# A change to a kernel

A Trainium2 kernel in raw Bass. Each change is traced through the code before it is run; then its result is given, and at the end why.

## The inputs

From the reference program:

~~~python
D_MODEL = 1024
BATCH = 1
SEQ = 512
DEPTH = 2
HEAD_DIM = 64
PLE_DIM = 256
GRID_W = 64
ROPE_THETA = 10000.0
RMS_EPS = 1e-6
D_FF = 2816
A_HEADS = 12
A_KV_HEADS = 4
A_GROUP = A_HEADS // A_KV_HEADS
A_RADIUS = 128
B_PAIRS = ((128, 1), (512, 4), (2048, 16))
B_SLOTS = 4
B_HEADS = B_SLOTS * len(B_PAIRS)
C_HEADS = D_MODEL // HEAD_DIM
NA_KH = 8
NA_KW = 16
A_Q = A_HEADS * HEAD_DIM
A_KV = A_KV_HEADS * HEAD_DIM
B_W = B_HEADS * HEAD_DIM
AB_IN = A_Q + 2 * A_KV + 3 * B_W
AB_OUT = A_Q + B_SLOTS * HEAD_DIM
C_IN = 3 * C_HEADS * HEAD_DIM
C_OUT = C_HEADS * HEAD_DIM
N_EVEN = (DEPTH + 1) // 2
N_ODD = DEPTH // 2
NEG_INF = -1e30
DEPTH_2 = 1
NORM_EPS = 1e-6
RWKV_HEADS = 8
RWKV_HEAD = 64
RWKV_W = RWKV_HEADS * RWKV_HEAD
DECAY_LORA = 64
ICLR_LORA = 64
GATE_LORA = 128
VRES_LORA = 32
RWKV_LN_EPS = 64e-5
N_DIR = 2
RWKV_COLS = 3 * RWKV_W + N_DIR * DECAY_LORA + N_DIR * ICLR_LORA + GATE_LORA
POOL_WINDOWS = (2, 4, 8, 16)
POOL_GROUPS = len(POOL_WINDOWS)
ATT_HEADS = 8
def setup_inputs(seed=0):
    out = dict(first_inputs(seed))
    for name, value in second_inputs(seed + 1).items():
        if name != "x":
            out[name + "_2"] = value
    return out
def setup_inputs(seed=0):
    import zlib
    import numpy as np
    out = dict(_drawn_inputs(seed))
    spreads = {}
    factors = {'norm_mix': 2.787,
     'sink_a': 64.0,
     'norm_ple': 3.532,
     'rwkv_w2_2': 4.778,
     'rwkv_k_k_2': 14.415,
     'rwkv_k_a_2': 2.777,
     'rwkv_ln_w_2': 3.422,
     'rwkv_ln_b_2': 7.748,
     'q_norm_2': 8.0,
     'k_norm_2': 8.0,
     'norm_ffn_2': 3.205}
    for name, (base, spread) in spreads.items():
        noise = np.random.default_rng([zlib.crc32(name.encode()), seed]).standard_normal(out[name].shape)
        drawn = base * np.exp(spread * noise) if base else spread * noise
        out[name] = __import__('jax').numpy.asarray(drawn.astype(out[name].dtype))
    for name, factor in factors.items():
        out[name] = (out[name] * factor).astype(out[name].dtype)
    return out
~~~

## The kernel

This version passes the check below. Parts that the changes do not touch are left out, as marked.

~~~python
from contextlib import ExitStack
import numpy as np
import concourse.bass as bass
from concourse import mybir
F32 = mybir.dt.float32
F32R = mybir.dt.float32r
ALU = mybir.AluOpType
ACT = mybir.ActivationFunctionType
AX_X = mybir.AxisListType.X
P = 128
S = 512
D = 1024
KT = 8
# ... lines 14 to 57 left out
    def up(self, kind, *key, also=(), by=1):
        kind, key = SIGNALS.get(kind, kind), (kind, *key)
        n = self.raised.get(kind, 0) + by
        self.raised[kind] = n
        if self.counting:
            self.value.update({name: (kind, n) for name in (key, *also)})
        assert self.value[key] == (kind, n) or by == 16, key
        return self.sem(kind)
    def at(self, *name):
        if not name or (self.counting and name not in self.value):
            return None, 0
        kind, n = self.value[name]
        return self.sem(kind), n
class Mute:
    def then_inc(self, sem, by=1):
        return self
# ... lines 74 to 81 left out
    def wait_ge(self, sem, n):
        if sem is not None and self.passed.get(id(sem), 0) < n:
            self.passed[id(sem)] = n
            self.e.wait_ge(sem, n)
class Quiet(Lane):
    def wait_ge(self, sem, n):
        pass
# ... lines 89 to 93 left out
        before = self.freed.get(i, ())
# ... lines 95 to 109 left out
def at(w, *ix):
    return each(lambda p: p[:, ix[0], :] if len(ix) == 1 else p[:, ix[0], ix[1], :], w)
# ... lines 112 to 127 left out
class Arena:
    def __init__(self, nc, at, made=None):
        self.nc, self.at, self.made = nc, at, [] if made is None else made
    def buf(self, n, name, dtype=F32):
        self.made.append(name)
        t = self.nc.alloc_sbuf_tensor_at(f"{name}{len(self.made)}", [P, n], dtype, offset=SBUF_AT + 4 * self.at)
        self.at += -(-n // 8) * 8
        return t[:, :]
    def pair(self, name, n=512):
        return (self.buf(n, name, F32R), self.buf(n, name, F32R))
    def copy(self):
        return Arena(self.nc, self.at, self.made)
# ... lines 140 to 146 left out
def plan_memory(k):
    a = Arena(k.nc, 0)
    k.ident, k.ones, k.bones, k.rot1, k.rot2 = (a.buf(P, "const") for _ in range(5))
    k.vecs = a.buf(NVEC, "vecs")
    k.cc = a.buf(24, "cc")
    sq_area = a.copy()
    token_area = a.copy()
    k.sq, k.sqsum = [a.buf(512, "sq") for _ in range(2)], a.buf(512, "sqsum")
    k.rstd, k.rstd8, k.gains = a.buf(512, "rstd"), a.buf(512, "rstd8"), a.buf(8, "gains")
    k.eps, k.eps_q, k.eps_y, k.eps_2 = (a.buf(8, "eps")[:, 0:1] for _ in range(4))
    k.wide = [a.buf(2 * SLOT, "slot")]
    h_area = a.copy()
    k.h = [a.buf(512, "h") for _ in range(KT)]
    top = a.copy()
    k.parts = [(a.buf(SLOT, "w_hi", F32R), a.buf(SLOT, "w_lo", F32R)) for _ in range(2)]
    k.xa = [a.pair("xa") for _ in range(KT)]
    z = a.copy()
    a = z.copy()
    hid = [a.pair("hid") for _ in range(FF)]
    sgs = [a.buf(512, "sg") for _ in range(4)]
    a = z.copy()
    k.xb = [a.pair("xb") for _ in range(KT)]
    after_xb = a.copy()
    hid2 = k.xa + [a.pair("hid") for _ in range(FF - KT)]
    assert a.at <= z.at + FF * 1024
    k.ffn_x, k.ffn_hid, k.ffn_sg = [k.xa, k.xb] * 2, [hid, hid2] * 2, sgs
    a = z.copy()
# ... lines 174 to 220 left out
    first_dead = b.copy()
# ... lines 222 to 241 left out
    m.BT, m.KT = ([[m.BK[:, d, j, :, (z ^ d) * 64:(z ^ d) * 64 + 64] for j in range(4)] for d in range(2)] for z in range(2))
    assert b.at <= z.at
    early = z.copy()
    early.at += 2048
    spare = Arena(k.nc, first_dead.at - 1024, a.made)
# ... lines 247 to 249 left out
    k.parts += [(first_dead.copy().buf(SLOT, "w_hi", F32R), Arena(k.nc, first_dead.at + SLOT, a.made).buf(SLOT, "w_lo", F32R))]
    d = first_dead.copy()
    m.sq = [d.buf(512, "ysq") for _ in range(4)]
    d = first_dead.copy()
    pooled, icnt = [d.buf(512, "pooled") for _ in range(4)], d.buf(2048, "icnt")
    b = top.copy()
    b.at += 8192
    k.xs = [b.pair("xs") for _ in range(KT)]
    assert b.at <= z.at
# ... lines 259 to 262 left out
    b = early.copy()
    x.raws = [b.buf(512, "raw") for _ in range(4)]
# ... lines 265 to 271 stand in the diff
    x.rT = k.cc[:, 19:23]
    inner = b.copy()
# ... lines 274 to 276 left out
    m.yc = [b.buf(512, "yc") for _ in range(4)]
    x.att = AttentionMap(inner, 512, 3, k.sq[0])
# ... lines 279 to 294 stand in the diff
    m = k.ex = Kernel()
    b = a.copy()
    m.hn_hi, m.hn_lo = (a.buf(4096, n, F32R).rearrange("p (i f) -> p i f", i=4) for n in ("hn_hi", "hn_lo"))
    m.ys = [b.pair("ys", 1024) for _ in range(4)]
    m.G = a.buf(4096, "G", F32R).rearrange("p (h i s) -> p h i s", h=2, i=4)
    once = [Arena(k.nc, a.at - 2048, a.made).buf(2 * SLOT, "slot")]
# ... lines 301 to 304 left out
    assert a.at <= z.at
    a = z.copy()
# ... lines 307 to 311 left out
    b = a.copy()
    m.lT, m.work, m.eq, m.ones5 = (a.buf(512, n) for n in ("logitT", "topk", "eq", "onesf"))
    m.onehot = [b.buf(512, "onehot", F32R) for _ in range(4)]
    m.hn_full = a.copy().buf(4096, "hn_full").rearrange("p (i f) -> p i f", i=4)
# ... lines 316 to 324 left out
    order, first = [], {}
    def add(name, blocks, floats, split=True):
        first[name] = len(order)
        order.extend((b, floats, split) for b in blocks)
# ... lines 329 to 356 left out
        for name, pair in (("exp_gate", i), ("exp_up", i), ("exp_down", i - 1)):
# ... lines 358 to 361 left out
    k.order, k.first = weight_order(k.ins)
# ... lines 363 to 367 left out
    for b, (src, n, split) in enumerate(k.order):
# ... lines 369 to 405 left out
def vec(k, name, i=0):
    return k.vecs[:, VEC[name] + i:VEC[name] + i + 1]
def sp_weights(k, upto):
    sp, L = k.sp, k.led
    while k.brought < min(upto, len(k.order)):
        b = k.brought
        src, n, split = k.order[b]
# ... lines 413 to 420 left out
def act_weight(k, b):
    if b not in k.part_of:
        return
    act, L = k.act, k.led
    act.wait_ge(*L.at("w_in", b))
    act.wait_ge(*L.at(*k.part_of[b][1]))
    act.e.activation(part(k, b)[0], slot(k, b), ACT.Copy).then_inc(L.up("w_hi", b))
def dve_weight(k, b):
    if b not in k.part_of:
        return
    dve, L = k.dve, k.led
    hi, lo = part(k, b)
    dve.wait_ge(*L.at("w_hi", b))
    dve.e.tensor_tensor(lo, slot(k, b), hi.bitcast(F32), ALU.subtract).then_inc(L.up("w_lo", b))
def pe_norm(k, nm):
    pe, L = k.pe, k.led
# ... lines 437 to 441 left out
    pool, L = k.pool, k.led
# ... lines 443 to 447 left out
def act_norm(k, nm, i, gain=None, x=None, free=()):
    act, L = k.act, k.led
# ... lines 450 to 455 left out
    if gain:
        act.wait_ge(*L.at(*free))
        act.e.activation(x[i][0], k.h[i], ACT.Copy, scale=vec(k, gain, i)).then_inc(L.up("x_hi", nm, i))
def dve_norm(k, nm, i, gain, x):
    dve, L = k.dve, k.led
    dve.wait_ge(*L.at("x_hi", nm, i))
    dve.e.scalar_tensor_tensor(out=x[i][1], in0=k.h[i], scalar=vec(k, gain, i), in1=x[i][0].bitcast(F32), op0=ALU.mult,
                               op1=ALU.subtract).then_inc(L.up("x_lo", nm, i))
def act_root(k, nm, free=()):
    act, L = k.act, k.led
# ... lines 466 to 470 left out
    dve, L = k.dve, k.led
# ... lines 472 to 474 left out
    pe, e, L = k.pe, k.pe.e, k.led
# ... lines 476 to 488 left out
        up, freed = k.banks.take(("up", f, m), ("up_scaled", f, m))
# ... lines 490 to 507 left out
    act, e, L = k.act, k.act.e, k.led
# ... lines 509 to 525 left out
    dve, e, L = k.dve, k.dve.e, k.led
# ... lines 527 to 538 left out
        e.tensor_tensor(u, k.banks.of("up", f, m)[:, :], k.rstd, ALU.mult).then_inc(L.up("up_scaled", f, m))
# ... lines 540 to 553 left out
    pe, e, L = k.pe, k.pe.e, k.led
# ... lines 555 to 573 left out
    pe, e, L = k.pe, k.pe.e, k.led
# ... lines 575 to 579 left out
    pool, L = k.pool, k.led
# ... lines 581 to 584 left out
    sp, L, m = k.sp, k.led, k.ab
# ... lines 586 to 590 left out
        for to, fro in ((c, c + 32), (c + 32, c)):
            sp.e.dma_start(turned[to:to + 32, :], raw[fro:fro + 32, :]).then_inc(L.up(f"rot{i % 2}", "ab", i, by=16), 16)
def dve_rope(k, i, dst):
    dve, L, m = k.dve, k.led, k.ab
# ... lines 595 to 603 left out
    pe, e, L = k.pe, k.pe.e, k.led
# ... lines 605 to 616 left out
    dve, L = k.dve, k.led
# ... lines 618 to 621 left out
    pe, e, L = k.pe, k.pe.e, k.led
# ... lines 623 to 633 left out
    act, e, L = k.act, k.act.e, k.led
# ... lines 635 to 639 left out
    pe, e, L = k.pe, k.pe.e, k.led
# ... lines 641 to 690 left out
def act_attention(k, st, m, units):
    act, e, L = k.act, k.act.e, k.led
    n = len(units)
    for t in range(n + 6):
        if 0 <= t - 6 < n:
# ... lines 696 to 699 left out
            e.activation(m.rb[s % 3], k.banks.of("pv", st, s)[:, P:2 * P], ACT.Copy).then_inc(L.up("inv_out", st, s))
        if 0 <= t - 4 < n:
# ... lines 702 to 705 left out
            for g in range(0, nb, 4):
                c = min(4, nb - g) * P
                act.wait_ge(*L.at("turned", st, s, 0, g))
                e.activation(m.pt[s % 2][0][:, g * P:g * P + c], k.banks.of("turn", st, s, 0, g)[:, 0:c],
                             ACT.Copy).then_inc(L.up("probsT_a", st, s, g, also=[("probsT_a", st, s)]))
        if 0 <= t - 2 < n:
# ... lines 712 to 714 left out
            for par in range(2):
# ... lines 716 to 719 left out
                e.activation(sc[:, 0:w], src, ACT.Exp, bias=stat[:, 4 + par:5 + par], accum_out=stat[:, 6 + par:7 + par]).then_inc(
                    L.up("exps", st, s, par, also=[] if u["mask"] else [("scores_out", st, s, par, 0)]))
            if u["sink"] is not None:
                act.wait_ge(*L.at("sink_less", st, s))
                e.activation(stat[:, 8:10], stat[:, 8:10], ACT.Exp).then_inc(L.up("exp_sink", st, s))
def pool_attention(k, st, m, units):
    pool, L = k.pool, k.led
    for s in range(len(units)):
# ... lines 728 to 731 left out
        pool.e.tensor_tensor(out[1], m.ot[s % 3], out[0].bitcast(F32), ALU.subtract).then_inc(L.up("att_out", st, s))
def dve_attention(k, st, m, units):
    dve, e, L = k.dve, k.dve.e, k.led
    n = len(units)
    for t in range(n + 6):
# ... lines 737 to 745 left out
        if 0 <= t - 6 < n:
# ... lines 747 to 749 left out
            if s >= 3:
                dve.wait_ge(*L.at("att_out", st, s - 3))
# ... lines 752 to 791 left out
def ab_units(k):
    m, units = k.ab, []
    vr = [("v_out", "ab", g, 3) for g in range(4)]
    masks = [("mask_in", "ab"), vr[3]]
    halves = (slice(0, 64), slice(64, 128))
    for t, pair in enumerate(A_TILES):
        g2 = pair[0] // 6
        for i in range(4):
            lo, hi = max(0, i - 1), min(4, i + 2)
            ms = P * (lo - i + 1)
            units.append(dict(scores=[[[(tok(m.qa[t][ps], i), m.ka[g2][ps, lo * P:hi * P])]] for ps in halves],
                              mask=[[m.ma[:, ms:ms + (hi - lo) * P]]] * 2, mask_ready=masks,
                              sink=[m.sink[:, h:h + 1] for h in pair], sinks=m.sink[:, pair[0]:pair[1] + 1:3],
                              v=[[m.va[:, j, h // 3 * 64:h // 3 * 64 + 64] for j in range(lo, hi)] for h in pair], v_ready=vr[0:1],
                              out=cols(k.xa[t], slice(i * P, (i + 1) * P)), ready=[("roped", "ab", t), ("roped", "ab", 6 + g2)]))
    for s2 in range(2):
        t = [2 * g + s2 for g in range(3)]
        for r in range(4):
            units.append(dict(
                scores=[[[(cls(m.qb[t[0]][ps, :])[:, r, :], m.kb[t[0]][ps, :])],
                         [(cls(m.qb[t[g]][ps, :])[:, r, :], cls(m.kb[t[g]][ps, :])[:, r, :]) for g in (1, 2)]] for ps in halves],
                mask=[[m.mb1[:, r * 512:(r + 1) * 512], m.mb23]] * 2, mask_ready=masks, sink=None,
                v=[[m.vb[:, 0, j, s * 64:s * 64 + 64] for j in range(4)] + [m.vb[:, g, r, s * 64:s * 64 + 64] for g in (1, 2)]
                   for s in (2 * s2, 2 * s2 + 1)],
                v_ready=vr, out=tuple(cls(x)[:, r, :] for x in k.xa[6 + s2]),
                ready=[("roped", "ab", 8 + x) for x in t] + [("roped", "ab", 14 + x) for x in t]))
    return units
def act_classes(k):
    act, e, L, m = k.act, k.act.e, k.led, k.ab
    act.wait_ge(*L.at("roped", "ab", 19))
    for j in range(KT):
        e.activation(f4(m.xc[j][0]), cls(k.xa[j][0].bitcast(F32)), ACT.Copy).then_inc(L.up("class_hi", "ab", j))
def pool_classes(k):
    pool, e, L, m = k.pool, k.pool.e, k.led, k.ab
    pool.wait_ge(*L.at("roped", "ab", 19))
    for j in range(KT):
        e.tensor_copy(f4(m.xc[j][1]), cls(k.xa[j][1].bitcast(F32))).then_inc(L.up("class_lo", "ab", j))
def sp_ab(k):
    sp, e, L = k.sp, k.sp.e, k.led
# ... lines 831 to 837 left out
def pe_ab(k, nm, nx):
    m, b = k.ab, k.first
    pe_heads(k, "ab", nm, k.xa, [(b["ab_qk"] + j, 2) for j in range(10)], None, lambda: pe_norm(k, nm))
    pe_rstd_turn(k, "ab", nm)
# ... lines 842 to 848 stand in the diff
    act_root(k, nm, k.rstd_last)
    for j in range(1, 10):
        act_weight(k, b["ab_qk"] + j + 1)
    k.rstd_last = ("rstd_turned", "ab", 1)
    dst = [lambda i: m.va[:, i, :]] + [lambda i, g=g: m.vb[:, g, i, :] for g in range(3)]
    for g in range(4):
# ... lines 855 to 860 stand in the diff
def dve_ab(k, nm, nx, gain):
    dve, e, L, m, b = k.dve, k.dve.e, k.led, k.ab, k.first
    dst = m.qa + m.ka + m.qb + m.kb
    for i in range(20):
# ... lines 865 to 869 left out
        dve.wait_ge(*L.at("rstd", nm))
# ... lines 871 to 873 left out
        scale = 0.125 if i < 6 or 8 <= i < 14 else 1.0
        e.scalar_tensor_tensor(out=m.raws[i % 2], in0=k.banks.of("proj", "ab", i)[:, :], scalar=scale, in1=k.rstd, op0=ALU.mult,
# ... lines 876 to 891 left out
def pe_out(k, st, nx, b0, x, ready):
    pe, e, L = k.pe, k.pe.e, k.led
    for m in range(KT):
        b = b0 + m // 2
        w = views(part(k, b), "p (a k c) -> p a k c", a=2, k=KT)
        pe.wait_ge(*L.at("w_lo", b))
        bank, freed = k.banks.take(("out", st, m), ("h", nx, m))
        pe.wait_ge(*L.at(*freed))
        for i in range(KT):
            pe.wait_ge(*L.at(*ready(i)))
            last = three(e, bank[:, :], at(w, m % 2, i), x[i], i, KT)
        last.then_inc(L.up("out", st, m, also=[("w_used", b)] if m % 2 else []))
def act_out(k, st, nx, b0, gain, x, free):
    act, L = k.act, k.led
# ... lines 906 to 916 left out
def act_scaled(k, nm, i, gain):
    act, L = k.act, k.led
    act.e.activation(k.ex.xn[i], k.h[i], ACT.Copy, scale=vec(k, gain, i)).then_inc(L.up("h_scaled", nm, i))
def dve_out(k, st, nx, b0, gain, x):
    dve, e, L = k.dve, k.dve.e, k.led
    for m in range(KT):
# ... lines 923 to 925 left out
        if st == "mg":
            dve.wait_ge(*L.at("h_final", m))
# ... lines 928 to 930 left out
def c_units(k):
    m, units = k.c, []
    for t in range(8):
        for i in range(4):
            units.append(dict(scores=[[[(tok(m.q[t][ps], i), m.k[t][ps, :])]] for ps in (slice(0, 64), slice(64, 128))], sink=None,
# ... lines 936 to 938 left out
                              out=cols(k.xa[t], slice(i * P, (i + 1) * P)),
# ... lines 940 to 942 left out
    sp, e, L = k.sp, k.sp.e, k.led
# ... lines 944 to 948 left out
def pe_c(k, nm, nx):
    m, b = k.c, k.first
    pe_heads(k, "c", nm, k.xa, [(b["c_qk"] + j, 2) for j in range(8)], None, lambda: pe_norm(k, nm))
    pe_rstd_turn(k, "c", nm)
# ... lines 953 to 959 stand in the diff
    act_root(k, nm, k.rstd_last)
    for j in range(1, 8):
        act_weight(k, b["c_qk"] + j + 1)
# ... lines 963 to 968 stand in the diff
def dve_c(k, nm, nx, gain):
    dve, e, L, m, b = k.dve, k.dve.e, k.led, k.c, k.first
    dst = m.q + m.k
    for i in range(16):
# ... lines 973 to 977 left out
        dve.wait_ge(*L.at("rstd", nm))
        e.scalar_tensor_tensor(out=dst[i], in0=k.banks.of("proj", "c", i)[:, :], scalar=0.125 if i < 8 else 1.0, in1=k.rstd,
# ... lines 980 to 984 left out
    dve_out(k, "c", nx, b["c_out"], gain, k.xb)
def sp_ple(k, layer):
    sp, e, L = k.sp, k.sp.e, k.led
# ... lines 988 to 991 left out
    pe, e, L, m = k.pe, k.pe.e, k.led, k.ple
# ... lines 993 to 1010 left out
def act_ple(k, layer, nm, nx, gain):
    act, e, L, m = k.act, k.act.e, k.led, k.ple
    b0 = k.first[f"ple{layer}"]
    for j in range(2):
        act.wait_ge(*L.at("p_in", layer))
        e.activation(m.pp[j][0], m.p[j], ACT.Copy).then_inc(L.up("p_hi", layer, j))
# ... lines 1017 to 1030 left out
def dve_ple(k, layer, nm, nx, gain):
    dve, e, L, m = k.dve, k.dve.e, k.led, k.ple
    b0 = k.first[f"ple{layer}"]
    for j in range(2):
        dve.wait_ge(*L.at("p_hi", layer, j))
        e.tensor_tensor(m.pp[j][1], m.p[j], m.pp[j][0].bitcast(F32), ALU.subtract).then_inc(L.up("p_lo", layer, j))
    dve_weight(k, b0 + 1)
    for i in range(KT):
# ... lines 1039 to 1043 left out
        dve.wait_ge(*L.at("rstd", nm))
        if i >= 2:
            dve.wait_ge(*L.at("h", nx, i - 2))
        e.tensor_tensor(g, k.banks.of("ple_gate", layer, i)[:, :], k.rstd, ALU.mult).then_inc(L.up("ple_scaled", layer, i))
# ... lines 1048 to 1060 left out
    pe, L, m = k.pe, k.led, k.ple
# ... lines 1062 to 1067 left out
    pool, L, m = k.pool, k.led, k.ple
# ... lines 1069 to 1074 left out
def act_norm_twice(k, i):
    act, e, L, m = k.act, k.act.e, k.led, k.ple
    act.wait_ge(*L.at("h", "n8", i))
    for nm, sq, gain in (("n8", k.sq, 1.0), ("n9", m.sq, vec(k, "norm_final", i))):
# ... lines 1079 to 1082 left out
        e.activation(sq[i % 2], k.h[i], ACT.Square, scale=gain).then_inc(L.up("squared", nm, i))
    e.activation(k.xa[i][0], k.h[i], ACT.Copy, scale=k.gains[:, i:i + 1]).then_inc(L.up("x_hi", "n9", i))
def dve_gained(k, nm, i, x):
    dve, L = k.dve, k.led
    dve.wait_ge(*L.at("x_hi", nm, i))
    dve.wait_ge(*L.at("gains"))
    dve.e.scalar_tensor_tensor(out=x[i][1], in0=k.h[i], scalar=k.gains[:, i:i + 1], in1=x[i][0].bitcast(F32), op0=ALU.mult,
                               op1=ALU.subtract).then_inc(L.up("x_lo", nm, i))
def act_root_twice(k):
    act, e, L = k.act, k.act.e, k.led
    act.wait_ge(*L.at("root_sum"))
    e.activation(k.rstd, k.rstd, ACT.Sqrt, scale=1.0 / D, bias=k.eps_2).then_inc(L.up("root", "n9"))
    e.activation(k.rstd8, k.banks.of("norm", "n8")[:, :], ACT.Sqrt, scale=1.0 / D, bias=k.eps).then_inc(L.up("root", "n8"))
    k.sq_last = ("squares_in", "n9")
def dve_root_twice(k):
    dve, e, L = k.dve, k.dve.e, k.led
    dve.wait_ge(*L.at("squares_in", "n9"))
    dve.wait_ge(*L.at(*k.rstd_last))
    e.tensor_scalar(k.rstd, k.banks.of("norm", "n8")[:, :], EPS, None, ALU.mult).then_inc(L.up("root_part"))
    dve.wait_ge(*L.at("root_part"))
    e.tensor_tensor(k.rstd, k.banks.of("norm", "n9")[:, :], k.rstd, ALU.add).then_inc(L.up("root_sum"))
    dve.wait_ge(*L.at("root", "n9"))
    e.reciprocal(k.rstd, k.rstd).then_inc(L.up("rstd", "n9"))
def token_pick(k, i):
    return k.cc[:, 3 - i:7 - i]
def pool_token_pick(k):
    e, L = k.pool.e, k.led
    k.pool.wait_ge(*L.at("h_final", 7))
# ... lines 1111 to 1114 left out
    pe, e, L, m = k.pe, k.pe.e, k.led, k.ex
# ... lines 1116 to 1124 left out
def act_table(k, name, curve):
    k.act.e.activation(k.cc[:, 23:24], k.eps, curve).then_inc(k.led.up("table", name))
# ... lines 1127 to 1132 left out
    sp, L = k.sp, k.led
# ... lines 1134 to 1139 left out
    sp, L = k.sp, k.led
# ... lines 1141 to 1143 left out
    pe, e, L, m = k.pe, k.pe.e, k.led, k.rw
# ... lines 1145 to 1186 left out
    pe, e, L = k.pe, k.pe.e, k.led
# ... lines 1188 to 1197 left out
    pe, e, L = k.pe, k.pe.e, k.led
# ... lines 1199 to 1207 left out
    pe, e, L, m, x = k.pe, k.pe.e, k.led, k.rw, k.ax
    def bank_for(key, freed, held=False):
        bank, before = k.banks.take(key, freed, held)
# ... lines 1211 to 1268 left out
def act_rwkv(k):
    act, e, L, m = k.act, k.act.e, k.led, k.rw
    dec = float(np.exp(-0.5))
    dsts = [col(b, j) for b in (m.R, m.K, m.V) for j in range(4)] + m.lora
    def key_square(j):
        act.wait_ge(*L.at("shifted", 4 + j))
        e.activation(col(m.KK, j), col(m.K, j), ACT.Copy, scale=vec(k, "k_k", j)).then_inc(L.up("kk_raw", j))
        act.wait_ge(*L.at("kk_raw", j))
        e.activation(col(m.BON, j), col(m.KK, j), ACT.Square).then_inc(L.up("kk_sq", j))
    def sigmoids(d, z):
        dst, bias = (m.av, f"a0_{d}") if z else ((m.lw, m.X)[d], f"w0_{d}")
        for j in range(4):
# ... lines 1281 to 1283 left out
            e.activation(col(dst, j), k.banks.of("low", d, z, j)[:, :], ACT.Sigmoid, bias=vec(k, bias, j)).then_inc(
                L.up("low_sigmoid", d, z, j))
    def decays(j):
        act.wait_ge(*L.at("cum_in", 0, j))
        act.wait_ge(*L.at("cum_ex", 0, j))
        e.activation(col(m.X, j), col(m.X, j), ACT.Exp, scale=-dec).then_inc(L.up("decay_ex", 0, j))
        e.activation(col(m.P1, j), col(m.C, j), ACT.Exp, scale=-dec).then_inc(L.up("decay_in", 0, j))
        act.wait_ge(*L.at("decay_in", 0, j))
        e.activation(col(m.C, j), col(m.C, j), ACT.Exp, scale=dec).then_inc(L.up("grow", 0, j))
    def decays_back():
        for j in range(4):
            act.wait_ge(*L.at("cum_ex", 1, j))
            act.wait_ge(*L.at("cum_in", 1, j))
            e.activation(col(m.P1, j), col(m.P1, j), ACT.Exp, scale=-dec).then_inc(L.up("decay_ex", 1, j))
        for j in range(4):
            act.wait_ge(*L.at("bt", 0, j))
            act.wait_ge(*L.at("ktl", 0, j))
            e.activation(col(m.C, j), col(m.X, j), ACT.Exp, scale=dec).then_inc(L.up("grow", 1, j))
        for j in range(4):
            act.wait_ge(*L.at("grow", 1, j))
            e.activation(col(m.X, j), col(m.X, j), ACT.Exp, scale=-dec).then_inc(L.up("decay_in", 1, j))
    def mix(d):
        for j in range(4):
            act.wait_ge(*L.at("kk_iclr", d, j))
            e.activation(col(m.av, j), col(m.av, j), ACT.Identity, scale=vec(k, "k_a", j), bias=k.cc[:, 15 + j:16 + j]).then_inc(
# ... lines 1309 to 1311 left out
    for n, i in enumerate(RWKV_TILES):
# ... lines 1313 to 1331 left out
        if n < 14:
            act.wait_ge(*L.at("proj_out", "rw", i))
            act.wait_ge(*L.at("shift_own"))
            e.activation(dsts[i], m.raws[n % 3][:, 1:513], ACT.Copy, scale=k.cc[:, i:i + 1]).then_inc(L.up("shift_a", i))
    sigmoids(1, 0)
    act.wait_ge(*L.at("proj_out", "rw", 14))
    e.activation(m.lora[2], m.raws[2][:, 1:513], ACT.Copy, scale=k.cc[:, 14:15]).then_inc(L.up("shift_a", 14))
# ... lines 1339 to 1342 left out
def act_att_proj(k, i):
    act, e, L, x = k.act, k.act.e, k.led, k.ax
    act.wait_ge(*L.at("proj", "ax", i))
    e.activation(x.raws[i], k.banks.of("proj", "ax", i)[:, :], ACT.Copy, scale=vec(k, "q_norm" if i < 4 else "k_norm")).then_inc(
# ... lines 1347 to 1350 left out
def act_post(k):
    act, e, L, m, x, b = k.act, k.act.e, k.led, k.rw, k.ax, k.first
# ... lines 1353 to 1360 left out
    e.activation(m.y_root, k.banks.of("ysq_sum")[:, :], ACT.Sqrt, scale=1.0 / 64, bias=k.eps_y).then_inc(L.up("ysq_sum_out"))
    act_att_proj(k, 4)
    act_weight(k, b["w2_pool"] + 1)
    act.wait_ge(*L.at("qk_scaled"))
    e.activation(x.root, x.root, ACT.Sqrt, bias=k.eps_q).then_inc(L.up("qk_root"))
# ... lines 1366 to 1371 stand in the diff
        act.wait_ge(*L.at("v", "ax", 0, i))
        act.wait_ge(*L.at("rT", "ax"))
        e.activation(x.v[:, i, :], k.banks.of("v", "ax", 0, i)[:, 0:128], ACT.Copy, scale=x.rT[:, i:i + 1]).then_inc(
# ... lines 1375 to 1377 left out
def dve_shift(k, n):
    dve, e, L, m = k.dve, k.dve.e, k.led, k.rw
# ... lines 1380 to 1382 left out
    e.scalar_tensor_tensor(out=dst, in0=raw[:, 0:512], scalar=vec(k, "shift_prev", i), in1=dst, op0=ALU.mult, op1=ALU.add).then_inc(
        L.up("shift_b", i))
    dve.wait_ge(*L.at("shift_b", i))
    e.scalar_tensor_tensor(out=dst, in0=raw[:, 2:514], scalar=vec(k, "shift_next", i), in1=dst, op0=ALU.mult, op1=ALU.add).then_inc(
        L.up("shifted", i))
def dve_rwkv(k):
    dve, e, L, m = k.dve, k.dve.e, k.led, k.rw
# ... lines 1390 to 1394 left out
    def raw_in(n):
        i, raw = RWKV_TILES[n], m.raws[n % 3]
        dve.wait_ge(*L.at("proj", "rw", i))
        dve.wait_ge(*L.at("rstd", "n9"))
        dve.wait_ge(*L.at("raw_edge", 5))
        e.tensor_tensor(raw[:, 1:513], k.banks.of("proj", "rw", i)[:, :], k.rstd, ALU.mult).then_inc(L.up("proj_out", "rw", i))
# ... lines 1401 to 1405 left out
    def before(j):
        dve.wait_ge(*L.at("scan", 0, j))
        e.tensor_tensor(col(m.X, j), col(m.C, j), col(m.lw, j), ALU.subtract).then_inc(L.up("cum_ex", 0, j))
# ... lines 1409 to 1414 left out
    def behind():
        for j in range(4):
            dve.wait_ge(*L.at("scan", 1, j))
            whole = chunk64(col(m.P1, j))
            e.tensor_tensor(whole, whole[:, :, 63:64].to_broadcast([P, 8, 64]), whole, ALU.subtract).then_inc(L.up("cum_ex", 1, j))
# ... lines 1420 to 1493 left out
    dve, e, L, x = k.dve, k.dve.e, k.led, k.ax
# ... lines 1495 to 1503 left out
def dve_pool_in(k, i):
    dve, e, L, m = k.dve, k.dve.e, k.led, k.pl
    z, wd = m.z[i % 2], (2, 4, 8, 16)[i]
    dve.wait_ge(*L.at("proj", "pl", i))
    dve.wait_ge(*L.at("z_edge", 3))
    if i >= 2:
        dve.wait_ge(*L.at("pooled", i - 2))
    e.tensor_tensor(z[:, 8:520], k.banks.of("proj", "pl", i)[:, :], k.rstd, ALU.mult).then_inc(
        L.up("z_in", i, also=[("proj_out", "pl", i)]))
    dve.wait_ge(*L.at("z_in", i))
    src, n = z, 528
    for s in range(i + 1):
        st = 1 << s
        n -= st
        dst = m.bufs[s % 2]
        if s:
            dve.wait_ge(*L.at("z_sum", i, s - 1))
        e.tensor_tensor(dst[:, 0:n], src[:, 0:n], src[:, st:st + n], ALU.add).then_inc(L.up("z_sum", i, s))
        src = dst
    x0 = 8 - wd // 2
    dve.wait_ge(*L.at("z_sum", i, i))
    dve.wait_ge(*L.at("icnt_in"))
    e.tensor_tensor(m.pooled[i], src[:, x0:x0 + 512], m.icnt[:, i * 512:(i + 1) * 512], ALU.mult).then_inc(L.up("z_mean", i))
    dve.wait_ge(*L.at("z_mean", i))
    e.tensor_tensor(m.pooled[i], m.pooled[i], z[:, 8:520], ALU.subtract).then_inc(L.up("pooled", i))
def dve_post(k):
    dve, e, L, m, x, b = k.dve, k.dve.e, k.led, k.rw, k.ax, k.first
# ... lines 1531 to 1543 left out
    e.tensor_tensor(x.root, k.banks.of("qk_sum")[:, :], k.rstd, ALU.mult).then_inc(L.up("qk_part"))
    dve.wait_ge(*L.at("qk_part"))
    e.tensor_tensor(x.root, x.root, k.rstd, ALU.mult).then_inc(L.up("qk_scaled"))
# ... lines 1547 to 1550 left out
    e.tensor_tensor(x.root, x.root, k.rstd, ALU.mult).then_inc(L.up("qk_scale"))
# ... lines 1552 to 1555 left out
    dve_pool_in(k, 0)
    for i in range(5):
        dst = x.k if i == 4 else x.q[i]
# ... lines 1559 to 1566 stand in the diff
        e.tensor_tensor(col(k.y_rwkv, j), k.banks.of("g_sum", j)[:, :], m.yc[j], ALU.mult).then_inc(L.up("rwkv_out", j))
    dve_pool_in(k, 2)
    dve.wait_ge(*L.at("rstd_turned", "ax"))
    e.tensor_copy(x.rT, f4(k.banks.of("rT", "ax")[:, :])[:, :, 0]).then_inc(L.up("rT", "ax"))
    dve_pool_in(k, 3)
# ... lines 1572 to 1574 left out
    pool, e, L, m = k.pool, k.pool.e, k.led, k.rw
# ... lines 1576 to 1589 left out
    pool, e, L, m, x, p = k.pool, k.pool.e, k.led, k.rw, k.ax, k.pl
# ... lines 1591 to 1632 left out
    pe, e, L, m = k.pe, k.pe.e, k.led, k.rw
    A, C, V, S = "chunk_copy", "chunk_sum", "chunk_vector", "chunk_product"
    def bank_for(name, i, b, freed):
        bank, before = k.banks.take((name, i, b), freed)
# ... lines 1637 to 1770 left out
    act, e, L, m = k.act, k.act.e, k.led, k.rw
# ... lines 1772 to 1836 left out
    pool, e, L, m = k.pool, k.pool.e, k.led, k.rw
# ... lines 1838 to 1841 left out
    before = ("state_clear",)
# ... lines 1843 to 1858 left out
def dve_scan(k):
    dve, e, L, m = k.dve, k.dve.e, k.led, k.rw
# ... lines 1861 to 1868 left out
    for t, i, s in chunk_turns():
# ... lines 1870 to 1937 left out
        if i == 2 and s == 1:
            dve.wait_ge(*L.at("root", "n8"))
            e.reciprocal(k.rstd8, k.rstd8).then_inc(L.up("rstd", "n8"))
# ... lines 1941 to 1950 left out
def pool_input(k):
    pool, L = k.pool, k.led
    pool.wait_ge(*L.at("rstd", "n8"))
    for i in range(KT):
        pool.wait_ge(*L.at("x_lo", "xs", i))
        pool.e.tensor_scalar(k.h[i], k.h[i], vec(k, "norm_final", i), None, ALU.mult).then_inc(L.up("h_gained", i))
        pool.wait_ge(*L.at("h_gained", i))
        pool.e.tensor_tensor(k.h[i], k.h[i], k.rstd8, ALU.mult).then_inc(L.up("h_final", i))
def sp_pool(k):
    sp, L = k.sp, k.led
# ... lines 1961 to 1963 left out
    pe, e, L, m = k.pe, k.pe.e, k.led, k.pl
# ... lines 1965 to 1972 left out
def act_pool_mix(k):
    act, e, L, m = k.act, k.act.e, k.led, k.pl
    for i in range(4):
        act.wait_ge(*L.at("pool_mixed", i))
        e.activation(k.y_pool[i][0], m.pooled[i], ACT.Copy).then_inc(L.up("ypool_hi", i))
def dve_pool_mix(k):
    dve, e, L, m = k.dve, k.dve.e, k.led, k.pl
    for i in range(4):
        dve.wait_ge(*L.at("pool_mix", i))
        e.tensor_scalar(m.pooled[i], k.banks.of("pool_mix", i)[:, :], vec(k, "pool_scale", i), None, ALU.mult).then_inc(
            L.up("pool_mixed", i))
    for i in range(4):
        dve.wait_ge(*L.at("ypool_hi", i))
        e.tensor_tensor(k.y_pool[i][1], m.pooled[i], k.y_pool[i][0].bitcast(F32), ALU.subtract).then_inc(L.up("ypool_lo", i))
def ax_units(k):
    m, units = k.ax, []
    for t in range(4):
        for i in range(4):
            units.append(dict(scores=[[[(tok(m.q[t][ps], i), m.k[ps, :])]] for ps in (slice(0, 64), slice(64, 128))], mask=None,
                              sink=None, v=[[m.v[:, j, par * 64:par * 64 + 64] for j in range(4)] for par in range(2)],
                              out=cols(k.y_att[t], slice(i * P, (i + 1) * P)),
                              ready=[("roped", "ax", t), ("roped", "ax", 4)], v_ready=[("v_out", "ax", 0, 3)]))
    return units
def sp_ax(k):
    sp, L, m = k.sp, k.led, k.ax
# ... lines 1998 to 2001 left out
    for dst in (k.head_sum, k.key_sum, k.head_spread, k.key_spread):
        n = dst.shape[-1]
        sp.e.dma_start(dst, k.ins["hsel"][:, c:c + n]).then_inc(L.up("hsel_in", by=16), 16)
# ... lines 2005 to 2011 stand in the diff
            w = views(part(k, b), "p (k c) -> p k c", k=12)
# ... lines 2013 to 2015 left out
            for j in range(KT):
                last = three(e, gate[:, :], at(w, j), k.xs[j], j, KT)
# ... lines 2018 to 2022 left out
            y, ready = ys[z]
            for j in range(4):
# ... lines 2025 to 2031 stand in the diff
    for j in range(4):
        e.activation(m.yr[j][0], col(k.y_rwkv, j), ACT.Copy).then_inc(L.up("yr_hi", j))
    for i in range(KT):
        for z in range(3):
            act_weight(k, k.first["w2_gate"] + 3 * i + z + 1)
            sg = m.sgs[(3 * i + z) % 3]
            act.wait_ge(*L.at("gate2_scaled", i, z))
# ... lines 2039 to 2054 stand in the diff
            t = 3 * i + z
            sg = m.sgs[t % 3]
            dve.wait_ge(*L.at("gate2", i, z))
            if t >= 3:
                dve.wait_ge(*(L.at("branch_gated", i - 1, 0) if z == 0 else L.at("merge_add", i - 1, z)))
# ... lines 2060 to 2065 stand in the diff
            dve.wait_ge(*L.at("branch_gated", i, z))
            if z:
                if z == 2:
# ... lines 2069 to 2078 stand in the diff
    sp.wait_ge(*L.at("branch", 7, 2))
    for dst, src in ((m.router, k.ins["router"]), (m.fold, k.ins["fold"]), (m.iota, k.ins["iota"]), (m.slotcol, k.ins["slotcol"]),
                     (m.sels, k.ins["sels"])):
        sp.e.dma_start(dst, src).then_inc(L.up("router_in", by=16), 16)
def pool_experts(k):
    pool, e, L, m = k.pool, k.pool.e, k.led, k.ex
# ... lines 2085 to 2088 left out
    for i in range(4):
        for half in range(2):
            c = slice(half * 512, (half + 1) * 512)
            pool.wait_ge(*L.at("hn_full", i, half))
            e.tensor_tensor(m.hn_lo[:, i, c], m.hn_full[:, i, c], m.hn_hi[:, i, c].bitcast(F32), ALU.subtract).then_inc(
# ... lines 2094 to 2097 left out
    pe, e, L = k.pe, k.pe.e, k.led
# ... lines 2099 to 2113 left out
        last.then_inc(L.up(name, i, j, also=[("w_used", b0 + j)] + ([(name, i)] if j == 3 else [])))
def pool_last(k):
    pool, e, L, m = k.pool, k.pool.e, k.led, k.ex
# ... lines 2117 to 2122 left out
    pe, e, L, m = k.pe, k.pe.e, k.led, k.ex
    def bank_for(name, freed):
        bank, before = k.banks.take(name, freed)
# ... lines 2126 to 2235 left out
def act_experts(k, nm, nx):
    act, e, L, m = k.act, k.act.e, k.led, k.ex
    aff = m.small[:, 0:64].rearrange("p (i e) -> p i e", i=4)
    act.wait_ge(*L.at("token_sum"))
    e.activation(m.rT[:, 0:4], k.banks.of("token_sums")[:, 0:4], ACT.Sqrt, scale=1.0 / D, bias=k.eps).then_inc(L.up("token_root"))
# ... lines 2241 to 2259 left out
    def down(i):
# ... lines 2261 to 2263 left out
        for c in range(2):
            e.activation(m.ys[i % 4][0][:, c * 512:(c + 1) * 512], k.banks.of("exp_down", i, c)[:, :], ACT.Copy,
                         scale=m.vals[:, i:i + 1]).then_inc(L.up("ys_hi", i, c))
# ... lines 2267 to 2296 left out
    def root(i):
        act.wait_ge(*L.at("out_total", i))
        e.activation(m.out_r[:, i:i + 1], m.total[:, i:i + 1], ACT.Sqrt, scale=1.0 / D, bias=k.eps).then_inc(L.up("out_root", i))
# ... lines 2300 to 2309 left out
    for i in range(2):
        for half in range(2):
# ... lines 2312 to 2314 left out
            e.activation(y, y, ACT.Copy, scale=m.out_r[:, i:i + 1]).then_inc(L.up("out_low", i, half, also=[("normed", i, half)]))
def dve_experts(k, nm, nx):
    dve, e, L, m = k.dve, k.dve.e, k.led, k.ex
# ... lines 2318 to 2331 left out
    e.tensor_tensor(aff, aff, m4.unsqueeze(2).to_broadcast([P, 4, 16]), ALU.subtract).then_inc(L.up("logits"))
# ... lines 2333 to 2387 left out
    def down(i):
        for c in range(2):
            dve.wait_ge(*L.at("ys_hi", i, c))
            e.scalar_tensor_tensor(out=m.ys[i % 4][1][:, c * 512:(c + 1) * 512], in0=k.banks.of("exp_down", i, c)[:, :],
                                   scalar=m.vals[:, i:i + 1], in1=m.ys[i % 4][0][:, c * 512:(c + 1) * 512].bitcast(F32),
                                   op0=ALU.mult, op1=ALU.subtract).then_inc(L.up("ys_lo", i, c, also=[("exp_down_out", i, c)]))
# ... lines 2394 to 2450 left out
    finish(3)
def sp_start(k):
# ... lines 2453 to 2477 stand in the diff
        act_norm(k, "n0", i)
def dve_first(k):
    dve, e, L = k.dve, k.dve.e, k.led
    hi, lo = part(k, 0)
    dve.wait_ge(*L.at("vecs_in"))
# ... lines 2483 to 2491 stand in the diff
            L.up("w_lo", ("first", z), also=[("w_lo", 0)] if z else []))
    dve_weight(k, 1)
def sp_program(k):
# ... lines 2495 to 2506 left out
    sp_weights(k, f["c_out"] + 2)
# ... lines 2508 to 2572 left out
def pool_program(k):
    k.sum_last = ()
    for i, (dst, v) in enumerate(((k.eps, EPS), (k.eps_q, 64 * EPS), (k.eps_y, 64e-5), (k.eps_2, EPS * EPS))):
        k.pool.e.memset(dst, v).then_inc(k.led.up("eps", i))
# ... lines 2577 to 2595 left out
    k.brought = 0
# ... lines 2597 to 2774 left out
~~~

## The check

Each version is built for the chip and then run in the instruction-level simulator with its race detector on. The run must end, and the outputs must be finite and agree with the reference within bounds. A version can fail by a data race, a semaphore race, a deadlock, NaN or inf, wrong values, a read of memory that it has not written, or a refusal by the build. The simulator fills memory that was never written with NaN and refuses most reads of bytes that still belong to an earlier tile. The race detector takes semaphore waits and drains, with what follows from them, as order. Queue order serves between TensorE's matmuls and transposes, except in the row-tile case below; on another engine it does not order a compute instruction's write after an earlier compute instruction's read, whatever the distance. It also counts as data races, when nothing orders them, two engines on one PSUM bank and 32-partition quadrant, reads included; two matmuls from different row tiles of one tiling mode into one bank and quadrant; and two Pool instructions in which different Q7 cores both read or both write the same 16 partitions, the cores being counted from each operand's start partition. A wait on an engine's compute instruction covers its earlier compute instructions. Most reads of SBUF or PSUM bytes last written under another tensor's name are refused, padding included.

## Change 1, to the kernel above

~~~diff
--- before.py
+++ after.py
@@ -265,7 +265,7 @@
     b = early.copy()
     p = k.pl = Kernel()
     p.z, p.bufs, p.icnt, p.pooled = [b.buf(528, "pz") for _ in range(2)], [b.buf(528, "pb") for _ in range(2)], icnt, pooled
-    assert b.at <= early.at + 2176
+    assert b.at <= early.at + 2112
     b = after_dead.copy()
     x.q, x.k = [b.buf(512, "qx") for _ in range(4)], b.buf(512, "kx")
     x.v = b.buf(512, "vx").rearrange("p (i c) -> p i c", i=4)
@@ -279,16 +279,15 @@
     assert inner.at <= SBUF_END - 2 * SLOT
     b = early.copy()
     k.y_att = [b.pair("y_att") for _ in range(2)]
-    b.at = early.at + 2176
+    b.at = early.at + 2112
     k.y_att += [b.pair("y_att") for _ in range(2)]
     m = k.mg = Kernel()
     m.sgs = [b.buf(512, "sg") for _ in range(3)]
-    assert b.at <= first_dead.at
-    b = first_dead.copy()
     late_mg = [b.buf(512, "mg") for _ in range(4)]
     k.y_pool = [b.pair("y_pool") for _ in range(4)]
     m.yr = [b.pair("yr") for _ in range(4)]
     m.mg = [b.buf(512, "mg") for _ in range(4)] + late_mg
+    m.out = [b.pair("mg_out")] + k.xs[1:]
     assert b.at <= SBUF_END - 2 * SLOT
     far = Arena(k.nc, SBUF_END - 4 * SLOT, a.made)
     a = top.copy()
@@ -842,7 +841,7 @@
     for g in range(4):
         pe_values(k, "ab", g, b["ab_v"] + g, 256, *((k.xa, tok) if g < 2 else (m.xc, tok, ("class_hi", "class_lo"))))
     pe_attention(k, "ab", m.att, ab_units(k))
-    pe_out(k, "ab", nx, b["ab_out"], k.xa, lambda i: ("att_out", "ab", len(ab_units(k)) - 1))
+    pe_out(k, "ab", nx, b["ab_out"], k.xa, lambda i: ("att_out", "ab", 4 * i + 3))
 def act_ab(k, nm, nx, gain):
     m, b = k.ab, k.first
     act_weight(k, b["ab_qk"] + 1)
@@ -855,6 +854,8 @@
         act_weight(k, b["ab_v"] + g + 1)
         if g == 0:
             act_classes(k)
+        if g == 3:
+            act_table(k, "exp_ab", ACT.Exp)
         act_values(k, "ab", g, 256, dst[g], lambda i, z=4 * (g > 1): m.rT[:, z + i:z + i + 1])
     act_attention(k, "ab", m.att, ab_units(k))
     act_out(k, "ab", nx, b["ab_out"], gain, k.xb, ("att_out", "ab", len(ab_units(k)) - 1))
@@ -953,7 +954,7 @@
     for g in range(4):
         pe_values(k, "c", g, b["c_v"] + g, 256, k.xa, tok)
     pe_attention(k, "c", m.att, c_units(k))
-    pe_out(k, "c", nx, b["c_out"], k.xa, lambda i: ("att_out", "c", 31))
+    pe_out(k, "c", nx, b["c_out"], k.xa, lambda i: ("att_out", "c", 4 * i + 3))
 def act_c(k, nm, nx, gain):
     m, b = k.c, k.first
     act_weight(k, b["c_qk"] + 1)
@@ -963,6 +964,8 @@
     k.rstd_last = ("rstd_turned", "c", 1)
     for g in range(4):
         act_weight(k, b["c_v"] + g + 1)
+        if g == 3:
+            act_table(k, "exp_c", ACT.Exp)
         act_values(k, "c", g, 256, lambda i: m.v[:, i, g * 256:(g + 1) * 256], lambda i: m.rT[:, i:i + 1])
     act_attention(k, "c", m.att, c_units(k))
     act_out(k, "c", nx, b["c_out"], gain, k.xb, ("att_out", "c", 31))
@@ -1366,6 +1369,7 @@
     for j in range(4):
         act.wait_ge(*L.at("y_normed", j))
         e.activation(m.yc[j], m.yc[j], ACT.Identity, scale=vec(k, "ln_w", j), bias=vec(k, "ln_b", j)).then_inc(L.up("y_scaled", j))
+    act_table(k, "exp_ax", ACT.Exp)
     act_weight(k, b["w2_attv"])
     act_weight(k, b["w2_gate"])
     for i in range(4):
@@ -1559,8 +1563,8 @@
         dve.wait_ge(*L.at("qk_spread", i))
         dve.wait_ge(*L.at("turned_qk", i))
         e.tensor_tensor(dst, k.banks.of("qk_spread", i)[:, :], dst, ALU.mult).then_inc(L.up("roped", "ax", i))
+    dve_pool_in(k, 1)
     dve_weight(k, b["w2_attv"])
-    dve_pool_in(k, 1)
     for j in range(4):
         dve.wait_ge(*L.at("y_bonus", j))
         dve.wait_ge(*L.at("g_sum", j))
@@ -2005,7 +2009,7 @@
         c += n
 def pe_merge(k, nx):
     pe, e, L, m = k.pe, k.pe.e, k.led, k.mg
-    ys = [(m.yr, lambda j: ("yr_lo", j)), (k.y_pool, lambda j: ("ypool_lo", j)), (k.y_att, lambda j: ("att_out", "ax", 15))]
+    ys = [(m.yr, lambda j: ("yr_lo", j)), (k.y_pool, lambda j: ("ypool_lo", j)), (k.y_att, lambda j: ("att_out", "ax", 4 * j + 3))]
     for i in range(KT):
         for z in range(3):
             b = k.first["w2_gate"] + 3 * i + z
@@ -2025,7 +2029,7 @@
                 pe.wait_ge(*L.at(*ready(j)))
                 last = three(e, bank[:, :], at(w, KT + j), y[j], j, 4)
             last.then_inc(L.up("branch", i, z, also=[("w_used", b)]))
-    pe_out(k, "mg", nx, k.first["w2_out"], k.xs, lambda i: ("mg_lo", i))
+    pe_out(k, "mg", nx, k.first["w2_out"], m.out, lambda i: ("mg_lo", i))
 def act_merge(k, nx):
     act, e, L, m = k.act, k.act.e, k.led, k.mg
     act.wait_ge(*L.at("att_out", "ax", 15))
@@ -2039,16 +2043,22 @@
             e.activation(sg, sg, ACT.Sigmoid).then_inc(L.up("gate2_sigmoid", i, z))
             if i == z == 0:
                 act_pool_mix(k)
+        if i == 3:
+            act.wait_ge(*L.at("merged", 0))
+            e.activation(m.out[0][0], m.mg[0], ACT.Copy).then_inc(L.up("mg_hi", 0))
     act.wait_ge(*L.at("gate2", 7, 2))
-    for i in range(KT):
+    for i in range(1, KT):
         act.wait_ge(*L.at("merged", i))
-        e.activation(k.xs[i][0], m.mg[i], ACT.Copy).then_inc(L.up("mg_hi", i))
+        e.activation(m.out[i][0], m.mg[i], ACT.Copy).then_inc(L.up("mg_hi", i))
     act_out(k, "mg", nx, k.first["w2_out"], None, None, ())
 def dve_merge(k, nx):
     dve, e, L, m = k.dve, k.dve.e, k.led, k.mg
     for j in range(4):
         dve.wait_ge(*L.at("yr_hi", j))
         e.tensor_tensor(m.yr[j][1], col(k.y_rwkv, j), m.yr[j][0].bitcast(F32), ALU.subtract).then_inc(L.up("yr_lo", j))
+    def split(i):
+        dve.wait_ge(*L.at("mg_hi", i))
+        e.tensor_tensor(m.out[i][1], m.mg[i], m.out[i][0].bitcast(F32), ALU.subtract).then_inc(L.up("mg_lo", i))
     for i in range(KT):
         for z in range(3):
             dve_weight(k, k.first["w2_gate"] + 3 * i + z + 1)
@@ -2060,6 +2070,9 @@
             e.tensor_tensor(sg, k.banks.of("gate2", i, z)[:, :], k.rstd, ALU.mult).then_inc(L.up("gate2_scaled", i, z))
             if i == z == 0:
                 dve_pool_mix(k)
+            if t == 3 * KT - 1:
+                for j in (1, 2, 3):
+                    split(j)
             dve.wait_ge(*L.at("gate2_sigmoid", i, z))
             dve.wait_ge(*L.at("branch", i, z))
             e.tensor_tensor(sg if z else m.mg[i], sg, k.banks.of("branch", i, z)[:, :], ALU.mult).then_inc(L.up("branch_gated", i, z))
@@ -2069,10 +2082,11 @@
                     dve.wait_ge(*L.at("merge_add", i, 1))
                 e.tensor_tensor(m.mg[i], m.mg[i], sg, ALU.add).then_inc(
                     L.up("merge_add", i, z, also=[("merged", i)] if z == 2 else []))
+        if i == 4:
+            split(0)
     k.rstd_last = ("gate2_scaled", 7, 2)
-    for i in range(KT):
-        dve.wait_ge(*L.at("mg_hi", i))
-        e.tensor_tensor(k.xs[i][1], m.mg[i], k.xs[i][0].bitcast(F32), ALU.subtract).then_inc(L.up("mg_lo", i))
+    for i in range(4, KT):
+        split(i)
     dve_out(k, "mg", nx, k.first["w2_out"], None, None)
 def sp_experts(k):
     sp, L, m = k.sp, k.led, k.ex
@@ -2453,25 +2467,28 @@
     sp, e, L, c = k.sp, k.sp.e, k.led, k.ins["consts"]
     e.dma_start(k.vecs, k.ins["vecs"]).then_inc(L.up("vecs_in", by=16), 16)
     src = k.order[0][0]
-    for z in range(2):
+    def first_half(z):
         e.dma_start(slot(k, 0)[:, z * 1024:(z + 1) * 1024], src[:, z * 1024:(z + 1) * 1024]).then_inc(L.up(f"first_in{z}", by=16), 16)
-    k.brought = 1
     for i in range(KT):
         e.dma_start(k.h[i], k.ins["x"][i]).then_inc(L.up(f"x_in{i}", by=16, also=[("h", "n0", i)]), 16)
+        if i == 0:
+            first_half(0)
+    first_half(1)
+    k.brought = 1
     for dst, src in ((k.ones, c[1]), (k.ident, c[0]), (k.bones, c[2]), (k.rot1, c[3]), (k.rot2, c[4])):
         e.dma_start(dst, src).then_inc(L.up("const_in", by=16), 16)
 def act_first(k):
     act, e, L = k.act, k.act.e, k.led
     hi = part(k, 0)[0]
+    act.wait_ge(*L.at("eps", 3))
+    act_table(k, "copy", ACT.Copy)
     act.wait_ge(*L.at("vecs_in"))
     for z in range(2):
-        if z:
-            for i in range(KT):
-                act.wait_ge(*L.at("h", "n0", i))
-                e.activation(k.xa[i][0], k.h[i], ACT.Copy, scale=vec(k, "norm_ffn1_0", i)).then_inc(L.up("x_hi", "n0", i))
+        for i in range(1, KT) if z else (0,):
+            act.wait_ge(*L.at("h", "n0", i))
+            e.activation(k.xa[i][0], k.h[i], ACT.Copy, scale=vec(k, "norm_ffn1_0", i)).then_inc(L.up("x_hi", "n0", i))
         act.wait_ge(*L.at(f"first_in{z}"))
         e.activation(hi[:, z * 1024:(z + 1) * 1024], slot(k, 0)[:, z * 1024:(z + 1) * 1024], ACT.Copy).then_inc(L.up("first_hi", z))
-    act.wait_ge(*L.at("eps", 3))
     for i in range(KT):
         if i == 2:
             act_weight(k, 1)
@@ -2483,9 +2500,8 @@
     e.tensor_tensor(k.gains, k.vecs[:, VEC["norm_final"]:VEC["norm_final"] + 8], k.vecs[:, VEC["norm_mix_2"]:VEC["norm_mix_2"] + 8],
                     ALU.mult).then_inc(L.up("gains"))
     for z in range(2):
-        if z:
-            for i in range(KT):
-                dve_norm(k, "n0", i, "norm_ffn1_0", k.xa)
+        for i in range(1, KT) if z else (0,):
+            dve_norm(k, "n0", i, "norm_ffn1_0", k.xa)
         c = slice(z * 1024, (z + 1) * 1024)
         dve.wait_ge(*L.at("first_hi", z))
         e.tensor_tensor(lo[:, c], slot(k, 0)[:, c], hi[:, c].bitcast(F32), ALU.subtract).then_inc(
~~~

### Trace

1. Hunks in order.
 - The pool-branch buffers' assert drops from 2176 to 2112 floats.
 - The second `y_att` pairs start at early+2112. `b = first_dead.copy()` and its assert go, so `late_mg`, `y_pool`, `yr` and `mg` now follow `m.sgs` directly. `m.out` adds one pair and reuses `k.xs[1:]`.
 - `pe_out` for ab, c and the merge's `y_att` wait on `att_out` 4*i+3 instead of the last unit.
 - `act_table` calls are added in ab, c and post (`k.cc[:, 23:24]`).
 - `dve_pool_in(k, 1)` goes ahead of `dve_weight(k, b["w2_attv"])`.
 - The merge splits into `m.out`, tile 0 early, tiles 1 to 3 at t = 23.
 - The start reorders the DMAs, the x_hi/x_lo of tile 0 and the `eps` wait.

2. Pool buffers. Four `buf(528)` calls each advance 528 (a multiple of 8), so 2112 in all. The assert holds with equality. `y_att[0:2]` take 2*1024 = 2048 of early, below 2112, so the second pair of pairs at early+2112 does not touch the first.

3. The merge layout in floats from `early.at`, new version:
 - `y_att[2:4]` 2112 to 4160
 - `m.sgs` 4160 to 5696
 - `late_mg` 5696 to 7744
 - `y_pool` 7744 to 11840, with `y_pool[0][0]` at 7744 to 8256
 - `yr` to 15936, `mg[0:4]` to 17984, `mg_out` to 19008

 In the old version `sgs` ended at 2176+2048+1536 = 5760, and the removed `assert b.at <= first_dead.at` held, so first_dead is at early+5760+g with g >= 0. `late_mg` then started at first_dead, and `y_pool` at first_dead+2048.

4. What lives at first_dead while these are written? `d = first_dead.copy()` followed by `pooled, icnt = [d.buf(512, "pooled") ...]` puts `pooled` at first_dead to first_dead+2048, that is early+5760+g to early+7808+g. `pooled[3]` is its last 512 floats, ending at 7808+g. The old `late_mg` sat exactly on these 2048 floats, and the old `y_pool` began where `pooled` ends. Now `y_pool[0][0]` begins at 7744, which is at least 64 floats before that end. For g = 0 the overlap is columns 448 to 511 of `pooled[3]` with columns 0 to 63 of `y_pool[0][0]`; a larger g only widens the overlap.

5. Are the two ever live together? `dve_pool_mix` runs at i == z == 0 of the merge. For i = 0 to 3 it waits on `pool_mix` i and writes `m.pooled[i]`, raising `pool_mixed` i. `act_pool_mix` waits on `pool_mixed` i, then writes `k.y_pool[i][0]` from `m.pooled[i]`.
 - First trip: ACT waits only on `pool_mixed` 0, then writes `y_pool[0][0]`, including the 64 or more shared floats.
 - Meanwhile DVE proceeds to pooled[1], pooled[2] and pooled[3], waiting only for `pool_mix` 1 to 3, which PE raises. It waits for nothing of ACT until `ypool_hi` 0, after all four writes.

 So ACT's write of `y_pool[0][0]` and DVE's write of `pooled[3]` touch the same bytes with no order either way. The Trainium skill's architecture overview page states that engines run in parallel and synchronise only through semaphores, so nothing else separates them.

6. Could an earlier event order them? ACT would need `pool_mixed` 3 before its first copy, but the wait is `L.at("pool_mixed", i)` with i = 0. DVE would need an ACT signal after the copy; the first is `ypool_hi` 0, waited on in the second loop. PE's pool-mix lines are left out, but PE would have to wait on `ypool_hi` 0 before `pool_mix` 3 for an order to exist. Nothing printed asks for that.

7. Further consequence. Whichever write lands last, a read under the other name follows: ACT reads `m.pooled[3]` at i = 3, and DVE reads `y_pool[0][0]` in its second loop. One of these meets bytes last written under another tensor's name. That refusal comes after both conflicting writes, so the race is met before it.

8. Remaining `late_mg` question: does `mg[4]` to `mg[7]` now disturb `pooled`? Those are first written at merge i = 4, by DVE, behind the `ypool_lo` work of i = 0; `mg[4]` still precedes any read by name through `merged`. The end of the region reaches early+19008, guarded by `assert b.at <= SBUF_END - 2 * SLOT`. What else lies there is in left-out lines.

9. `att_out` indices. In `ab_units` tiles t = 0 to 5 give units 4t to 4t+3 into `k.xa[t]`, and s2 = 0, 1 gives 24 to 27 and 28 to 31 into `k.xa[6+s2]`. So i = 0 waits for 3, i = 5 for 23, i = 7 for 31: matched. `c_units` gives 4 per t for 8 tiles, and `ax_units` 4 per t for 4, ending at 15. The signal is Pool's, raised after the lo half.

10. `act_table` writes column 23 of `k.cc`, which is 24 wide; `x.rT` holds 19 to 22. At the start, `k.eps` is read after `at("eps", 3)`, now moved ahead of it. No clash is visible.

11. Split order at t = 23. DVE raises `gate2_scaled` 7,2, then waits on `mg_hi` 1 to 3. ACT issues the last sigmoid, waits on `gate2` 7,2, then copies tiles 1 onward. Tiles 1 to 3 were merged long before, and ACT reaches tile 4 only after tiles 1 to 3 are raised, so there is no cycle. The `k.xs` tiles are overwritten only after the final gate matmul. For tile 0, ACT copies at i == 3 after `merged` 0 and DVE splits at the end of i == 4, into its own pair.

12. Start. ACT's z = 0 trip takes tile 0, then `first_in0`; z = 1 takes 1 to 7, then `first_in1`. DVE mirrors it with `x_hi`. The SP order has x 0, first half 0, x 1 to 7, first half 1, all issued without waits, so this closes. The move of `dve_pool_in(k, 1)` changes DVE order only; whether PE needs that weight sooner lies in left-out lines.

13. Weighing. The certain fault is the overlap of `y_pool[0][0]` with the tail of `pooled[3]`, forced by the old assert and independent of g. It shows first as two unordered writes, ACT against DVE; the refused read under the wrong name comes next, then wrong values. The forecast is a data race in the pool-mix part of the merge.

Verdict before the run: it fails with a data race (chance of passing: 4 in 100).

### Result

The version read memory that it had not written, or went out of bounds.

~~~text
RuntimeError: Attempt to read data for sbuf tensor y_pool401_449 (id: 406) accessed memory that's potentially conflicting with
  - pooled328_376 (line 133, 
~~~

## Trying a fix

Steps 4 to 7 found it. The message's y_pool401_449 (id 406) is the tensor read; pooled328_376 is the conflicting one, after which the text is cut. The repair must move y_pool past pooled's tail without more space: two mg tiles, first written at i = 2 and 3, go ahead.

~~~diff
--- before.py
+++ after.py
@@ -284,8 +284,9 @@
     m = k.mg = Kernel()
     m.sgs = [b.buf(512, "sg") for _ in range(3)]
-    late_mg = [b.buf(512, "mg") for _ in range(4)]
+    late_mg = [b.buf(512, "mg") for _ in range(6)]
+    assert b.at >= first_dead.at + 2048
     k.y_pool = [b.pair("y_pool") for _ in range(4)]
     m.yr = [b.pair("yr") for _ in range(4)]
-    m.mg = [b.buf(512, "mg") for _ in range(4)] + late_mg
+    m.mg = [b.buf(512, "mg") for _ in range(2)] + late_mg
     m.out = [b.pair("mg_out")] + k.xs[1:]
     assert b.at <= SBUF_END - 2 * SLOT
~~~

`y_pool` now starts 8768 floats after `early`, past `pooled` while the gap g is at most 960, and the total is unchanged. The `mg` tiles over `pooled` are written from i = 2 on, after DVE's wait on `branch_gated` 0,0 covers its last reads of `pooled`. Risks are a larger gap, or a left-out buffer that relied on the old places of `yr` and `mg`, such as the router inputs. A pass is likelier than not. Chance of passing: 73 in 100.

The patched version passed the check.

The pass confirms that moving `y_pool` behind six `mg` tiles cures the overlap, and its assert shows g is at most 960; on a chip it was not run. Every part of change 1 stays, and the total is unchanged. "The repair must move" is too strong, since moving `pooled` away would end the overlap too; whether it had to be "without more space" cannot be told here, as no printed line shows how much lay free below `SBUF_END - 2 * SLOT`.

## Why change 1 failed

The deciding rule is the check's: most reads of SBUF or PSUM bytes last written under another tensor's name are refused. Before the change, `b = first_dead.copy()` kept the two tensors apart: `late_mg` filled the 2048 floats of `pooled`, and `y_pool` began where they ended. With that line gone and the second `y_att` pairs moved from early+2176 to early+2112, `y_pool` began at least 64 floats before the end of `pooled`.

A chip would be harmed too (not run): by the code, one tensor overwrites part of the other while both are needed.

The trace in hindsight. Steps 3 to 5 found the overlap correctly, and the patched version bears them out. Step 7 ranked it wrongly: "That refusal comes after both conflicting writes, so the race is met before it." It assumed, without a printed ground, that the race detector reports before a refused read stops the run. Step 13 and the verdict repeat this false ranking with "It shows first as two unordered writes".

For g below 960, where `y_pool[0][0]` and `pooled[3]` share bytes, the printed lines give a refused read in either order. With DVE's `pooled[3]` last, DVE's read of `y_pool[0][0]` is refused. With ACT's copy last, ACT's own read of `m.pooled[3]` at i = 3 is refused. The missing order between these two writes is real as well, but the message reports the refused read.

Steps 4 and 13 also overstate: the overlap of that exact pair narrows again once g passes 448, and "independent of g" fails for it, because `pooled[3]` begins at early+7296+g and leaves `y_pool[0][0]` once g reaches 960; then it meets later `y_pool` halves.

No second fault was claimed, and none showed.

To carry over. When a layout change moves one buffer onto another that is still live, check which reads meet bytes written under the other name in each order of the writes. If every order gives one, the refused read can stop the run before any race report, as it did here.
